# A change to a kernel

A Trainium2 kernel in raw Bass. Each change is traced through the code before it is run; then its result is given, and at the end why.

## The inputs

From the reference program:

~~~python
D_MODEL = 1024
BATCH = 1
SEQ = 512
DEPTH = 1
CTX_LEN = 256
GRID_W = 64
GDN_HEADS = 4
GDN_HEAD_DIM = 128
GDN_WIDTH = GDN_HEADS * GDN_HEAD_DIM
CONV_W = 5
CHUNK = 64
ROPE_BASE = 10000.0
NA_HEADS = 8
NA_HEAD_DIM = 64
NA_WIDTH = NA_HEADS * NA_HEAD_DIM
NA_ROWS = 8
NA_COLS = 16
MIX_WIDTH = GDN_WIDTH + NA_WIDTH
IN_COLS = 4 * GDN_WIDTH + 4 * GDN_HEADS + 3 * NA_WIDTH
N_EXPERTS = 16
CAPACITY_FACTOR = 2
D_EXPERT = 1024
EPS = 1e-6
DEPTH_2 = 2
N_META = 16
D_MIX = D_MODEL
D_POOL = D_MIX // 4
D_CONV = D_MIX // 4
D_RET = D_MIX - D_POOL - D_CONV
POOL_WINDOWS = (2, 4, 8, 16)
N_POOL_GROUPS = len(POOL_WINDOWS)
POOL_GROUP = D_POOL // N_POOL_GROUPS
CONV_WIDTH = 31
RET_HEADS = 4
RET_HEAD_DIM = D_RET // RET_HEADS
D_FF = ((8 * D_MODEL // 3 + 63) // 64) * 64
D_IN = D_POOL + 2 * D_CONV + 4 * D_RET
DEEPNORM_ALPHA = (2.0 * DEPTH_2) ** 0.25
DEEPNORM_BETA = (8.0 * DEPTH_2) ** -0.25
LN_EPS = 1e-5
_drawn_inputs = setup_inputs
def setup_inputs(seed=0):
    out = dict(first_inputs(seed))
    for name, value in second_inputs(seed + 1).items():
        if name != "x":
            out[name + "_2"] = value
    return out
def setup_inputs(seed=0):
    import zlib
    import numpy as np
    out = dict(_drawn_inputs(seed))
    spreads = {}
    factors = {'b_mod': 3.33,
     'norm_ffn': 2.715,
     'a_log': 3.447,
     'gdn_norm': 3.768,
     'na_rpb': 8.0,
     'pool_scale_2': 5.206,
     'conv_db_2': 8.0,
     'conv_ln_g_2': 6.159,
     'conv_ln_b_2': 8.0,
     'ret_gn_g_2': 5.336}
    for name, (base, spread) in spreads.items():
        noise = np.random.default_rng([zlib.crc32(name.encode()), seed]).standard_normal(out[name].shape)
        drawn = base * np.exp(spread * noise) if base else spread * noise
        out[name] = __import__('jax').numpy.asarray(drawn.astype(out[name].dtype))
    for name, factor in factors.items():
        out[name] = (out[name] * factor).astype(out[name].dtype)
    return out
~~~

## The kernel

This version passes the check below. Parts that the changes do not touch are left out, as marked.

~~~python
import numpy as np
import concourse.bass as bass
from concourse import mybir
from contextlib import ExitStack
F32 = mybir.dt.float32
F32R = mybir.dt.float32r
U32 = mybir.dt.uint32
ALU = mybir.AluOpType
ACT = mybir.ActivationFunctionType
AX = mybir.AxisListType
P = 128
D = 1024
# ... lines 13 to 32 left out
L = T + NMETA
LH = L // 2
DFF = 2752
FT = -(-DFF // P)
W13C = FT // 2
GROUPS = [(0, 7), (7, 7), (14, FT - 14)]
# ... lines 39 to 116 left out
    out, at = {}, 0
# ... lines 118 to 123 left out
        self.arena, self.at, self.end, self.base = arena, start, end, base
# ... lines 125 to 142 left out
        at = sorted(s.num for s in self.held)
# ... lines 144 to 156 left out
def build(nc, A, out):
    with ExitStack() as ctx:
        def sem(name):
            return ctx.enter_context(nc.semaphore(name))
        TOTAL = 53100
# ... lines 162 to 167 left out
        E = dict(nc=nc, A=A, out=out, sem=sem, arena=arena, PS=PS, slots=slots, arrived=arrived,
                 used=used, TOTAL=TOTAL, arena_at=arena_at,
                 low=nc.alloc_sbuf_tensor_at("low", [P, RING * SLOT], F32, offset=arena_at))
        HIGH = RING * SLOT
# ... lines 172 to 174 left out
        E["rows"] = nc.dram_tensor("mod_rows", (2, D), F32, kind="Internal").ap()
# ... lines 176 to 181 left out
    sem = PhaseSems(nc)
# ... lines 183 to 186 left out
    B.at = RING * SLOT + HT_AT
# ... lines 188 to 194 left out
    B.at = ht_at + DK * NT * P
# ... lines 196 to 411 left out
def attention(E, V):
    nc, A, arena, PS, slots = (E[k] for k in ("nc", "A", "arena", "PS", "slots"))
    sem = V["sem"]
# ... lines 415 to 479 left out
    def split_low(dve, n, m):
        dve.wait_ge(wh, CHT * (n - MODR) + m + 1)
        nc.vector.tensor_tensor(slice_of(w_lo(n), m), slice_of(slot_of(n), m), slice_of(w_hi, m).bitcast(F32), ALU.subtract).then_inc(wl, 1)
# ... lines 483 to 490 left out
    with nc.Block("na_project") as block:
# ... lines 492 to 599 left out
        def _(dve):
# ... lines 601 to 607 left out
            for k in LO_V:
                dve.wait_ge(h_sb, KORD.index(k) + 1)
                nc.vector.tensor_tensor(hg_lo[:, k, :], hg[:, k, :], hg_hi[:, k, :].bitcast(F32), ALU.subtract).then_inc(hl_v, 1)
# ... lines 611 to 613 left out
            for g in range(len(groups)):
# ... lines 615 to 618 left out
                if g == 2:
                    for half in range(2):
                        dve.wait_ge(ch_a, half + 1)
                        ks = slice(4 * half, 4 * half + 4)
                        nc.vector.tensor_tensor(hc_lo[:, ks, :], hc[:, ks, :], hc_hi[:, ks, :].bitcast(F32), ALU.subtract).then_inc(cl_v, 1)
                first, second = mod_step(g)
                if second is not None:
# ... lines 626 to 636 left out
                if first is not None:
# ... lines 638 to 643 left out
        def _(pool):
            for k in LO_P:
                pool.wait_ge(h_sb, KORD.index(k) + 1)
                nc.gpsimd.tensor_tensor(hg_lo[:, k, :], hg[:, k, :], hg_hi[:, k, :].bitcast(F32), ALU.subtract).then_inc(hl_p, 1)
# ... lines 648 to 677 left out
    sem = attend_sem
# ... lines 679 to 687 left out
    def values(a, t):
        if t < TCT:
            return nv[:, t, :]
        t -= TCT
        if 0 < a < 3:
            return nvs_b if a - 1 + t == 2 else nvs_a[:, a - 1 + t, :]
        return (nv[:, TCT + t, :], None, None, nv[:, TCT + 2 + t, :])[a]
    with nc.Block("na_attend") as block:
        @block.sync
        def _(sp):
            V["sem"].clear(sp)
# ... lines 699 to 710 left out
        def _(pe):
            for i in range(N + LAG + 1):
# ... lines 713 to 740 left out
                if 0 <= j < N:
# ... lines 742 to 751 left out
                    for t in range(TCT + 2):
                        for e in range(2):
                            h = 2 * hp + e
                            last = nc.tensor.matmul(PS[e * DN:(e + 1) * DN, 7, 0:P], values(a, t)[:, h * DN:(h + 1) * DN],
# ... lines 756 to 758 left out
        def _(dve):
            for i in range(N + LAG + 2):
# ... lines 761 to 778 left out
                if i == N + 1:
                    n = MODR + 3
                    dve.wait_ge(ah, 1)
                    nc.vector.tensor_tensor(slice_of(w_lo(n), 0), slice_of(slot_of(n), 0), slice_of(w_hi, 0).bitcast(F32), ALU.subtract).then_inc(al, 1)
# ... lines 783 to 827 left out
    V["sem"].release()
# ... lines 829 to 834 left out
def delta_rule(E, V):
    nc, A, arena, PS, slots = (E[k] for k in ("nc", "A", "arena", "PS", "slots"))
    sem = PhaseSems(nc)
# ... lines 838 to 865 left out
        sem(x) for x in ("tk_ps", "tk_sb", "sq_sb", "ss_sb", "nrm_ready", "nrm_sqrt", "tok_ready", "pad_zero"))
# ... lines 867 to 890 left out
    def split_low(dve, gi):
# ... lines 892 to 894 left out
        nc.vector.tensor_tensor(slice_of(w_lo(n), m), slice_of(slot_of(n), m), slice_of(w_hi, m).bitcast(F32), ALU.subtract).then_inc(gw, 1)
# ... lines 896 to 933 left out
    NS, NLEV_X = NLEV, NLEV - 1
# ... lines 935 to 944 left out
    (g_sb, k_sb, dm_sb, am_sb, x0_sb, de_sb, ae_sb, lt_sb, vn_sb, o_cp, l_sb, xt0_sb, a_sb, x_sb, xt_sb, at_sb, s_sb, o_add,
     ks_sb, qs_sb, r_sb, sg_sb) = ([sem(f"{x}{d}") for d in range(2)] for x in (
         "g_sb", "k_sb", "dm_sb", "am_sb", "x0_sb", "de_sb", "ae_sb", "lt_sb", "vn_sb", "o_cp", "l_sb", "xt0_sb", "a_sb",
# ... lines 948 to 956 left out
    def spread_decay(pool, s):
        for d in range(2):
# ... lines 959 to 961 left out
            nc.gpsimd.tensor_tensor(B[d]["GD"], spread(g[:, t, d * HG:d * HG + HG], P), over(C[STRICT_G[d]], HG),
                                    ALU.mult).then_inc(g_sb[d], 1)
# ... lines 964 to 999 left out
    def decay(pe, s):
        for d in range(2):
            if s >= 2:
                pe.wait_ge(ks_sb[d], s - 1)
            pe.wait_ge(g_sb[d], s + 1)
# ... lines 1005 to 1650 left out
def experts(E, V):
    nc, A, arena, PS, slots = (E[k] for k in ("nc", "A", "arena", "PS", "slots"))
    sem = PhaseSems(nc)
# ... lines 1654 to 1702 left out
        sem(x) for x in ("ht_ps", "ht_sb", "lg_ps", "lg_ready", "aff_e", "aff_done", "aft_ps", "aft_sb", "code_done",
                         "ct_ps", "code_zero"))
    def load_expert_chunk(sp, n, s):
        sp.dma_start(slots[s], A["wts"][bass.ds(W1N + RING * n + s, 1), :, :].rearrange("a p n -> (a p) n")).then_inc(arrived[s], 16)
    with nc.Block("route") as block:
# ... lines 1708 to 1733 left out
        def _(pool):
            for x in (2, 3):
                pool.wait_ge(oh_a, 5 + x)
                nc.gpsimd.tensor_tensor(out_part(out_lo[1], x), out_raw(1, x), out_part(out_hi[1], x).bitcast(F32), ALU.subtract).then_inc(ol_p, 1)
# ... lines 1738 to 1844 left out
        def _(dve):
# ... lines 1846 to 1866 left out
            def out_low(hf, x):
                dve.wait_ge(oh_a, 4 * hf + x + 1)
                nc.vector.tensor_tensor(out_part(out_lo[hf], x), out_raw(hf, x), out_part(out_hi[hf], x).bitcast(F32), ALU.subtract).then_inc(ol_v, 1)
            def tile_low(t):
                dve.wait_ge(yh_a, 2 - t)
                nc.vector.tensor_tensor(of_tile(y_lo, t), of_tile(yT, t), of_tile(y_hi, t).bitcast(F32), ALU.subtract).then_inc(yl_v, 1)
# ... lines 1873 to 1890 left out
            nc.vector.tensor_tensor(aff, lg, spread(m4, NE), ALU.subtract).then_inc(lg_ready, 1)
# ... lines 1892 to 1926 left out
    GATE, UP = [HI, LO], [LO, HI]
# ... lines 1928 to 1938 left out
    with nc.Block("experts") as block:
# ... lines 1940 to 2106 left out
        def _(dve):
# ... lines 2108 to 2133 left out
            def pair(i, last=False):
# ... lines 2135 to 2154 left out
                for half in range(2):
                    dve.wait_ge(yh_sb, 2 * i + (half + 1))
                    lo, hi = half * 512, (half + 1) * 512
                    nc.vector.tensor_tensor(ye_lo[:, lo:hi], ye[:, lo:hi], ye_hi[:, lo:hi].bitcast(F32), ALU.subtract).then_inc(yl_sb, 1)
# ... lines 2159 to 2192 left out
ITEM = D // 2
FROM = (0, 1, 0, 2, None, 3, 1)
SUMMED = {4: 1, 3: 2, 2: 3, 6: 4}
CSIZE, PIECES = [], []
eighth = 0
PAIR = 3 * P
PLAIN = 7
PAIR_ORDER = (0, 1, 3, 2, 5, 4, PLAIN, 6)
ITEM_AT, SET_WIDTH = [], []
def add_chunk(pieces):
    global eighth
    at = 0
    for n, room in pieces:
        if room in (7, 8):
            size = ITEM if room == 7 else PAIR
            ITEM_AT.append({})
            SET_WIDTH.append(size)
            for x in range(7) if room == 7 else PAIR_ORDER:
                ITEM_AT[-1][x] = len(PIECES)
                start, m = (4 * PAIR, 2 * P) if x == PLAIN else (size * (FROM[x] or 0), size)
                PIECES.append((len(CSIZE), at + start, m, eighth % 8, (len(ITEM_AT) - 1, x)))
                eighth += 1
        else:
            while eighth % 2 or eighth % 8 + abs(room) > 8 or (room < 0 and eighth % 8 != 6):
                eighth += 1
            PIECES.append((len(CSIZE), at, n, eighth % 8, None))
# ... lines 2219 to 2226 left out
for kind in ("ffn", "mixer", "ffn"):
    assert eighth % 8 == 0
    if kind == "ffn":
        for f0, nf in GROUPS:
# ... lines 2231 to 2242 left out
            add_chunk([BOTH])
        for _ in range(2):
            add_chunk([SINGLE] * 2)
NS = len(PIECES)
NSETS = len(ITEM_AT)
SETS = NSEVEN + 2 * NPAIR
S_FFN = 6 + 7 * NSEVEN + 1 + 2 * NPAIR * 8 + DK
S_MIX = S_FFN
# ... lines 2251 to 2257 stand in the diff
def second_block(E):
    nc, A, PS, arrived = (E[k] for k in ("nc", "A", "PS", "arrived"))
    HIGH = RING * SLOT
    low, high = E["low"], E["high"]
    slots = [low[:, s * SLOT2:(s + 1) * SLOT2] for s in range(RAW)]
    sem = E["sem"]
    o2, n2 = offsets(table2())
    B, tab, res, lnin = E["high_map"], E["tab2"], E["res"], E["lnin"]
# ... lines 2266 to 2271 left out
    B.at = -(-B.at // 8) * 8
# ... lines 2273 to 2277 left out
    B.at = -(-B.at // 8) * 8
    g_at = B.at
    GF = max(nf for _, nf in GROUPS)
    g_hi, g_lo = f32r("g_hi", g_at, GF, L), f32r("g_lo", g_at + GF * L, GF, L)
    GD = 6
# ... lines 2283 to 2294 left out
    key_sum = Map(low, s1_at, M2.at).take(ITEM)
    g_32 = Map(high, g_at + GF * L, E["TOTAL"], HIGH).take(GF, L)
# ... lines 2297 to 2311 left out
    def bank(b, h=None):
        return PS[:, b:b + 2, 0:LH] if h is None else PS[:, b + h, 0:LH]
# ... lines 2314 to 2317 left out
    def sums(b, fin):
        return PS[:, b, :] if fin else bank(b)
    def part(ap, h):
        return ap if h is None else ap[:, h * LH:(h + 1) * LH]
    class Sig:
        def __init__(self, name, per, first=0):
            self.sem, self.per, self.first = sem(name), per, first
        def wait(self, eng, l, n):
            eng.wait_ge(self.sem, n if l is None else l * self.per + (self.first + n))
    class LnSig:
        def __init__(self, name, per, first=None):
            self.per, self.sig = per, Sig(name, 3 * per, per if first is None else first)
            self.sem = self.sig.sem
        def wait(self, eng, l, uu, n):
            self.sig.wait(eng, l, n if l is None else uu * self.per + n)
# ... lines 2333 to 2338 left out
    FIRST_ORDER = ([("hi", 0, k, (0,)) for k in range(5)] + [("sums", 1), ("hi", 0, 5, (0,))] + [("hi", 0, k, (1,)) for k in range(6)] +
# ... lines 2340 to 2351 left out
    def halved(l, uu):
        return l is not None and not last_norm(l, uu)
    def summed(eng, l, uu, m, h=None):
        if l is None:
# ... lines 2356 to 2361 left out
    def centred(eng, l, uu, k, h=None):
        order = TO_CENTRE[None if l is None else halved(l, uu)]
# ... lines 2364 to 2367 left out
    def quads(b, at, x, first, last, mean="mean_d", js=range(4)):
# ... lines 2369 to 2388 left out
    def ln_half_pe(pe, l, uu, work):
        for kind, k, *h in [(*w, None)[:3] for w in work]:
# ... lines 2391 to 2399 left out
            elif kind == "rest":
                centred(pe, l, uu, k, h)
                last = quads(R_BANK, 256, res[:, k, :], k == 4, k == DK - 1, js=range(4) if h is None else (2 * h, 2 * h + 1))
                if k == DK - 1:
                    last.then_inc(ln_ep.sem, 1)
            elif kind == "square":
                ln_q.wait(pe, l, uu, SQUARED.index((k, h)) + 1)
                last = quads(S_BANK, 0, sqT[:, k, :], k == 0, k == DK - 1, js=range(4) if h is None else (2 * h, 2 * h + 1))
# ... lines 2408 to 2415 left out
    def ln_pe(pe, l, uu, at):
# ... lines 2417 to 2436 left out
        if at == "end" and l is None:
# ... lines 2438 to 2448 left out
    def ln_gain(l, uu):
        return lnin[:, 0:DK] if l is None else pr["ln_g"][:, uu * DK:(uu + 1) * DK]
    def ln_shift(l, uu):
        return lnin[:, DK:] if l is None else pr["ln_b"][:, uu * DK:(uu + 1) * DK]
    def params(eng, l, uu):
        if l is not None and uu == 0:
            par_in.wait(eng, l, 16)
    def ln_dve(dve, l, uu, evacuate):
        def minus(k):
            return nc.vector.tensor_tensor(halves(res[:, k, :]), halves(res[:, k, :]), bank(C_BANK), ALU.subtract)
# ... lines 2459 to 2461 left out
        def half_minus(h, k):
            x = part(res[:, k, :], h)
            nc.vector.tensor_tensor(x, x, PS[:, E_BANK[h], 0:LH], ALU.subtract)
# ... lines 2465 to 2467 left out
        def variance(h):
# ... lines 2469 to 2472 left out
            nc.vector.scalar_tensor_tensor(vq[r, :], PS[r, S_BANK, 0:QN], LN_EPS, dsq[r, :], ALU.add, ALU.subtract).then_inc(ln_e.sem, 1)
# ... lines 2474 to 2477 left out
        if l is None:
# ... lines 2479 to 2549 left out
    def ln_act(act, l, uu, split):
# ... lines 2551 to 2583 left out
        if l is None:
# ... lines 2585 to 2625 left out
    def ln_pool(pool, l, uu, split):
        if last_norm(l, uu):
            return
        def low(h, k):
            ln_f.wait(pool, l, uu, h * DK + k + 1)
            nc.gpsimd.tensor_tensor(part(h_lo[:, k, :], h), part(hT[:, k, :], h), part(h_hi[:, k, :], h).bitcast(F32),
                                    ALU.subtract).then_inc(ln_lp.sem, 1)
        if l is not None:
            split(0)
            split(1)
        for k in range(DK):
            if l is not None and k == 3:
                split(2)
            low(0, k)
        if l is not None:
# ... lines 2641 to 2647 left out
    w_h, w_lv, w_lp = Sig("w_h", NS), Sig("w_lv", sum(ON_VECTOR)), Sig("w_lp", NS - sum(ON_VECTOR))
# ... lines 2649 to 2651 left out
    def landed(eng, l, c):
        eng.wait_ge(arrived[c % RAW], 16 * (base + c // RAW + 1) if l is None else
                    l * (16 * LAYC // RAW) + 16 * (base + c // RAW + 1))
    def piece(i):
        c, at, n, e, x = PIECES[i % NS]
        s = slice(e * ITEM, e * ITEM + n)
        raw = key_sum[:, 0:n] if x and x[1] == 4 else slots[c % RAW][:, at:at + n]
        return c + (LAYC if i >= NS else 0), raw, w_hi[:, s], w_lo[:, s]
    def eighths(i):
        _, _, n, e, _ = PIECES[i % NS]
        return {x % 8 for x in range(e, e + -(-n // ITEM))}
    def split_act(act, l, i):
# ... lines 2664 to 2668 left out
        if occupant is not None and (l is not None or i > 3):
            product_done, n = last_product[occupant]
            product_done.wait(act, l, n)
        f, x = PIECES[i % NS][4] or (0, 0)
        if x in SUMMED:
            ws_sb.wait(act, l, 4 * f + SUMMED[x])
        nc.scalar.activation(hi, raw, ACT.Copy).then_inc(w_h.sem, 1)
    def split_pool(pool, l, i):
        if ON_VECTOR[i % NS]:
            return
        _, raw, hi, lo = piece(i)
        w_h.wait(pool, l, i + 1)
        if i % NS in LAST_DOWN:
            n, r = (GROUPS[-1][1] - 1) * P, slice(P // 2, P)
            nc.gpsimd.drain()
            nc.gpsimd.tensor_tensor(hi[r, n:], raw[r, n:], hi[r, n:].bitcast(F32), ALU.subtract)
            nc.gpsimd.drain()
            raw, hi, lo = raw[:, 0:n], hi[:, 0:n], lo[:, 0:n]
        nc.gpsimd.tensor_tensor(lo, raw, hi.bitcast(F32), ALU.subtract).then_inc(w_lp.sem, 1)
    def split_vector(dve, l, i):
        _, raw, hi, lo = piece(i)
        w_h.wait(dve, l, i + 1)
        nc.vector.tensor_tensor(lo, raw, hi.bitcast(F32), ALU.subtract).then_inc(w_lv.sem, 1)
    def low_done(eng, l, i):
        more, j = divmod(i, NS)
        w_l = w_lv if ON_VECTOR[j] else w_lp
        w_l.wait(eng, l, more * w_l.per + sum(x == ON_VECTOR[j] for x in ON_VECTOR[:j + 1]))
    def blocks_of(q):
        c, at, n = PIECES[ITEM_AT[q][0]][0:3]
        return c, n, [slots[c % RAW][:, at + n * x:at + n * (x + 1)] for x in range(4)]
    def weight_sum_1(dve, l, q):
        c, n, (a11, a12, a21, a22) = blocks_of(q)
        landed(dve, l, c)
        if q:
            low_done(dve, l, ITEM_AT[q - 1][4])
            ws_sb.wait(dve, l, 4 * q - 1)
        elif l:
            low_done(dve, l - 1, ITEM_AT[-1][4])
            ws_sb.wait(dve, l - 1, 4 * NSETS - 1)
        nc.vector.tensor_tensor(key_sum[:, 0:n], a21, a22, ALU.add).then_inc(ws_sb.sem, 1)
    def weight_sum_3(dve, l, q):
        c, n, (a11, a12, a21, a22) = blocks_of(q)
        ws_sb.wait(dve, l, 4 * q + 1)
        nc.vector.tensor_tensor(a21, a11, a21, ALU.subtract).then_inc(ws_sb.sem, 1)
    def weight_sum_2(dve, l, q):
        c, n, (a11, a12, a21, a22) = blocks_of(q)
        low_done(dve, l, ITEM_AT[q][0])
        ws_sb.wait(dve, l, 4 * q + 2)
        nc.vector.tensor_tensor(a11, key_sum[:, 0:n], a11, ALU.subtract).then_inc(ws_sb.sem, 1)
    def weight_sum_4(dve, l, q):
        c, n, (a11, a12, a21, a22) = blocks_of(q)
        low_done(dve, l, ITEM_AT[q][1])
        ws_sb.wait(dve, l, 4 * q + 3)
        nc.vector.tensor_tensor(a12, a12, a11, ALU.subtract).then_inc(ws_sb.sem, 1)
# ... lines 2723 to 2736 left out
    def first_three(pe, l, uu, i, fin=False):
# ... lines 2738 to 2745 left out
        for kind, h, *at in FIRST_ORDER:
# ... lines 2747 to 2762 left out
            elif late and kind == "sums":
# ... lines 2764 to 2767 left out
    UP = 7
    up_ps, sl_sb, g_sb, gh_sb, gl_sb = Sig("up_ps", 2 * UP), *(Sig(x, 2 * FT) for x in ("sl_sb", "g_sb", "gh_sb", "gl_sb"))
# ... lines 2770 to 2775 left out
    def tile_set(w, f):
        return w * SETS + f - F_SEVEN[0] + NPAIR * sum(f >= f0 + nf for f0, nf in GROUPS)
    def pair_set(w, g, p):
        return tile_set(w, sum(GROUPS[g]) - 1) + 1 + p
    PAIR_STEPS = [(0, 0), (0, 1)]
    PAIR_OUT = [(0, "x1")]
    for p in range(NPAIR):
        PAIR_STEPS += [(p, 3), (p, 2)] + [(p + 1, 0)] * (p + 1 < NPAIR) + [(p, 5), (p, 4)] + [(p + 1, 1)] * (p + 1 < NPAIR) + [(p, PLAIN), (p, 6)]
        PAIR_OUT += [(p, "y4"), (p, "x3")] + [(p + 1, "x1")] * (p + 1 < NPAIR) + [(p, x) for x in ("x5", "z", "y", "w", "x")]
    OUT_OF = {"x1": (0, 0, 0, 0), "z": (2, PLAIN, 0, 0), "x3": (0, 2, 1, 0), "y": (1, PLAIN, 1, 0), "y4": (1, 3, 1, 1), "x5": (0, 4, 1, 1),
              "w": (3, PLAIN, 1, 1), "x": (0, 6, 0, 1)}
# ... lines 2787 to 2789 left out
    t1_sb, t2_sb, t3_sb, t4_sb = (Sig(x, 4 * (GD // 2)) for x in ("t1_sb", "t2_sb", "t3_sb", "t4_sb"))
    t1h_sb, t3h_sb, t24h_sb = (Sig(x, 4 * (GD // 2)) for x in ("t1h_sb", "t3h_sb", "t24h_sb"))
    t1l_sb, t3l_sb, t24l_sb = (Sig(x, 4 * (GD // 2)) for x in ("t1l_sb", "t3l_sb", "t24l_sb"))
    def paired_group(g):
        return g < len(GROUPS) - 1
    def group_of(f):
        return next(g for g, (f0, nf) in enumerate(GROUPS) if f0 <= f < f0 + nf)
    def in_pairs(f):
        g = group_of(f)
        return paired_group(g) and f - GROUPS[g][0] < GD
    def sum_at(w, g, k):
        return (2 * w + g) * (GD // 2) + k
# ... lines 2802 to 2805 left out
    def pair_bank(g, p, b):
        return 4 * ((GROUPS[g][0] + GD - 1 + p) % 2) + b
# ... lines 2808 to 2821 left out
    def g_full(f, f0):
        return g_32[:, f - f0, :]
    def hidden_sums(dve, l, w, fin):
        ln_lp.wait(dve, l, 2 * w - 1, 2 * DK)
        h0, h1 = tokens_of(0, fin), tokens_of(1, fin)
        b11, b12, b21, b22 = hT[:, 0:4, h0], hT[:, 0:4, h1], hT[:, 4:8, h0], hT[:, 4:8, h1]
        nc.vector.tensor_tensor(b11, b12, b11, ALU.subtract).then_inc(ts_sb.sem, 1)
        nc.vector.drain()
        nc.vector.tensor_tensor(b12, b22, b12, ALU.subtract).then_inc(ts_sb.sem, 1)
        nc.vector.drain()
        nc.vector.tensor_tensor(b22, b22, b11, ALU.subtract).then_inc(ts_sb.sem, 1)
        nc.vector.drain()
        nc.vector.tensor_tensor(b21, b21, b22, ALU.subtract).then_inc(ts_sb.sem, 1)
# ... lines 2835 to 2845 left out
    def hidden_sums_low(dve, l, w, fin):
        for n, x in enumerate(SUM_ORDER):
# ... lines 2848 to 2850 left out
            for hi in sum_high(x, fin):
                m = hi.shape[1]
                last = nc.vector.tensor_tensor(t_lo[:, at:at + m, ts], hT[:, at:at + m, ts], hi.bitcast(F32), ALU.subtract)
                at += m
            last.then_inc(tl_sb.sem, 1)
    def seven_pe(pe, l, w, g, f0, f, fin):
        s, n = seventh(w, f), width(fin)
        x, y, z = (4 * (f % 2) + b for b in range(3))
        if f - f0 >= 2:
# ... lines 2860 to 2862 left out
            else:
                g_sb.wait(pe, l, w * FT + f - 1)
        else:
            pair_taken(pe, l, w, g - 1, 2 + f - f0, "x")
        for i, (b, of) in enumerate(((x, (0, 0)), (z, (4, 0)), (x, 2), (y, 3), (x, 1), (y, 4), (x, (4, 1)))):
# ... lines 2868 to 2871 left out
            wt = [v.rearrange("p (k n) -> p k n", n=P) for v in weights(pe, l, ITEM_AT[tile_set(w, f)][i])]
# ... lines 2873 to 2883 left out
    def pairs_pe(pe, l, w, g, fin):
        f0, nf = GROUPS[g]
        h0, h1, n = tokens_of(0, fin), tokens_of(1, fin), width(fin)
        def operands(x, k):
            if x == 0:
                return g_hi[:, k, h0], b_lo[:, k, h0]
            if x == 1:
                return g_hi[:, 3 + k, h0], b_lo[:, 3 + k, h0]
            if x == 6:
                return g_hi[:, 3 + k, h1], b_lo[:, 3 + k, h1]
            if x == 4:
                return g_hi[:, k, h1], g_lo[:, k, h0]
            if x == 3:
                return b_lo[:, k, h1], g_lo[:, k, h1]
            h = h1 if x == 2 else h0
# ... lines 2899 to 2903 left out
        for p, x in PAIR_STEPS:
            bank_x, bank_y, bank_z, bank_w = (pair_bank(g, p, b) for b in range(4))
            wt = [v.rearrange("p (k n) -> p k n", n=P) for v in weights(pe, l, ITEM_AT[pair_set(w, g, p)][x])]
# ... lines 2907 to 2914 left out
            elif p == 0 and x == 3:
                t3l_sb.wait(pe, l, sum_at(w, g, 2) + 1)
            elif p == 0 and x in (2, 5):
                t24l_sb.wait(pe, l, sum_at(w, g, 2) + 1)
            elif p == 0 and x == 4:
                t1l_sb.wait(pe, l, sum_at(w, g, 2) + 1)
# ... lines 2921 to 2926 left out
            elif x == PLAIN:
                if p == 0:
                    gl_sb.wait(pe, l, w * FT + f0 + nf)
                for b, m, h in ((bank_w, 1, h1), (bank_z, 0, h0), (bank_y, 1, h0)):
                    last = three(b, [v[:, m, :] for v in wt], (g_hi[:, GD, h], g_lo[:, GD, h]), b == bank_w, True)
                pair_taken(pe, l, w, g, p, "x5")
                last = three(bank_x, [v[:, 0, :] for v in wt], (g_hi[:, GD, h1], g_lo[:, GD, h1]), False, False)
            if x != PLAIN:
# ... lines 2935 to 2938 left out
    def ffn_pe(pe, l, w):
        i = w * S_FFN2
        fin = final(l, w)
        for g, (f0, nf) in enumerate(GROUPS):
            d0 = w * DN
            for f in range(f0, f0 + nf):
# ... lines 2945 to 2951 left out
                for z in range(2 if f < FT - 1 else 1):
# ... lines 2953 to 2955 left out
                    if f - f0 >= 2:
                        (g_sb if z else sl_sb).wait(pe, l, w * FT + f - 1)
# ... lines 2958 to 2969 left out
            for m, h in units:
# ... lines 2971 to 2978 left out
                for mm, f in [(m, f) for f in range(nf - paired)] + ([(0, nf - 1), (1, nf - 1)] if paired and m else []):
                    wm = held if mm == 0 else wt
                    if m == 0 and f == 0 and h is None:
# ... lines 2982 to 2985 left out
                    last = product(2 * (mm % apart), [x[:, f, :] for x in wm], (g_hi[:, f, :], g_lo[:, f, :]), f == 0, f == nf - 1, fin,
                                   range(2) if h is None else (h,), **(dict(pairs=STACKED) if f0 + f == FT - 1 else {}))
# ... lines 2988 to 2994 left out
    def ffn_act(act, l, w):
        i = w * S_FFN2
        fin = final(l, w)
        h0, h1 = tokens_of(0, fin), tokens_of(1, fin)
        down = [i + S_FFN - DK + m for m in range(DK)]
        def item(f, x):
            split_act(act, l, ITEM_AT[tile_set(w, f)][x])
        def pair_item(g, p, x):
            split_act(act, l, ITEM_AT[pair_set(w, g, p)][x])
        def gate_copy(f, f0):
            g_sb.wait(act, l, w * FT + f + 1)
            src = g_full(f, f0) if f < FT - 1 else gs[:, f % 2, :]
            ts = h0 if in_pairs(f) and f - f0 < 3 else slice(NMETA if fin else 0, L)
            nc.scalar.activation(g_hi[:, f - f0, ts], src[:, ts], ACT.Copy).then_inc(gh_sb.sem, 1)
        def first_sum_high(g, k):
            t1_sb.wait(act, l, sum_at(w, g, k) + 1)
            nc.scalar.activation(g_hi[:, k, h1], g_32[:, k, h0], ACT.Copy).then_inc(t1h_sb.sem, 1)
        def third_sum_high(g, k):
            t3_sb.wait(act, l, sum_at(w, g, k) + 1)
            nc.scalar.activation(b_lo[:, k, h1], g_32[:, k, h1], ACT.Copy).then_inc(t3h_sb.sem, 1)
        def other_sums_high(g, k):
            t2_sb.wait(act, l, sum_at(w, g, k) + 1)
            t4_sb.wait(act, l, sum_at(w, g, k) + 1)
            nc.scalar.activation(toks(t24_hi[k], fin), toks(g_32[:, 3 + k, :], fin), ACT.Copy).then_inc(t24h_sb.sem, 1)
# ... lines 3019 to 3027 left out
        def seven(g, f0, nf, f):
# ... lines 3029 to 3036 left out
            if before is not None and before < 3:
                after[5].append((first_sum_high, g, before))
            elif before is not None:
# ... lines 3040 to 3050 left out
            if f == F_SEVEN[0]:
                g_sb.wait(act, l, w * FT + f - 1)
# ... lines 3053 to 3056 left out
            if f == F_SEVEN[0]:
                g_sb.wait(act, l, w * FT + f)
            kept(f, 3, gs[:, 0, h0], 0)
# ... lines 3060 to 3063 left out
            kept(f, 5, gs[:, 0, h1], 0)
            c11_sb.wait(act, l, seventh(w, f) + 1)
            nc.scalar.activation(g_full(f, f0)[:, h0], g_full(f, f0)[:, h0], ACT.Silu)
# ... lines 3067 to 3077 left out
        for g, (f0, nf) in enumerate(GROUPS):
            for f in range(f0, f0 + nf):
# ... lines 3080 to 3095 left out
                if f >= 2:
                    g_sb.wait(act, l, n - 1)
                if f < FT - 1:
                    nc.scalar.activation(toks(gs[:, f % 2, :], fin), sums(4 * (f % 2), fin), ACT.Silu).then_inc(sl_sb.sem, 1)
                else:
                    nc.scalar.activation(toks(gs[64:128, f % 2, :], fin), sums(4, fin)[0:64], ACT.Silu).then_inc(sl_sb.sem, 1)
# ... lines 3102 to 3118 left out
                for p in range(1, NPAIR):
                    for x in PAIR_ORDER:
                        pair_item(g, p, x)
                for x in range(7):
                    item(f0 + nf, x)
            else:
                for x in range(3, DK):
                    split_act(act, l, down[x])
# ... lines 3127 to 3139 stand in the diff
            nc.gpsimd.tensor_tensor(g_lo[:, k, h0], g_32[:, k, h0], g_hi[:, k, h1].bitcast(F32), ALU.subtract).then_inc(t1l_sb.sem, 1)
        def third_sum_low(g, k):
            t3h_sb.wait(pool, l, sum_at(w, g, k) + 1)
            nc.gpsimd.tensor_tensor(g_lo[:, k, h1], g_32[:, k, h1], b_lo[:, k, h1].bitcast(F32), ALU.subtract).then_inc(t3l_sb.sem, 1)
        def other_sums_low(g, k):
            t24h_sb.wait(pool, l, sum_at(w, g, k) + 1)
            nc.gpsimd.tensor_tensor(toks(g_lo[:, 3 + k, :], fin), toks(g_32[:, 3 + k, :], fin), toks(t24_hi[k].bitcast(F32), fin),
                                    ALU.subtract).then_inc(t24l_sb.sem, 1)
        first = w * S_FFN2
        for i in range(first + 4, first + 6):
            split_pool(pool, l, i)
        for x in range(7):
            split_pool(pool, l, ITEM_AT[tile_set(w, F_SEVEN[0])][x])
        for g, (f0, nf) in enumerate(GROUPS):
            for f in range(max(f0, F_SEVEN[0]), min(f0 + nf, FT - 1)):
                last = f == f0 + nf - 1
                if f + 1 == FT - 1:
                    continue
                at = [i for i in sorted(ITEM_AT[pair_set(w, g, 0) if last else tile_set(w, f + 1)].values()) if not ON_VECTOR[i]]
                sums = paired_group(g) and f - 1 - f0 in range(3, GD)
# ... lines 3160 to 3180 stand in the diff
            split_pool(pool, l, i)
    def ffn_dve(dve, l, w):
        fin = final(l, w)
        h0, h1, wide = tokens_of(0, fin), tokens_of(1, fin), width(fin)
        def low_item(f, *xs):
            for x in xs:
                split_vector(dve, l, ITEM_AT[tile_set(w, f)][x])
        def pair_low(g, p, x):
            split_vector(dve, l, ITEM_AT[pair_set(w, g, p)][x])
        def gate_low(f, f0):
            gh_sb.wait(dve, l, w * FT + f + 1)
            j = f - f0
            src = g_full(f, f0) if f < FT - 1 else gs[:, f % 2, :]
            dst = b_lo[:, j, :] if in_pairs(f) else g_lo[:, j, :]
            ts = h0 if in_pairs(f) and j < 3 else slice(NMETA if fin else 0, L)
            nc.vector.tensor_tensor(dst[:, ts], src[:, ts], g_hi[:, j, ts].bitcast(F32), ALU.subtract).then_inc(gl_sb.sem, 1)
            if not in_pairs(f):
                return
            gl_sb.wait(dve, l, w * FT + f + 1)
            g = group_of(f)
# ... lines 3201 to 3208 stand in the diff
            nc.vector.tensor_tensor(toks(g_full(f, f0), fin), toks(g_full(f, f0), fin), toks(gs[:, 0, :], fin), ALU.mult).then_inc(g_sb.sem, 1)
        def seven(g, f0, nf, f):
            s = seventh(w, f)
            alone = f == f0 + nf - 1 or f + 1 not in F_SEVEN
            to_pairs = alone and paired_group(g)
            followed = f > f0 and f - 1 in F_SEVEN
            q = tile_set(w, f) + 1
            if not alone or to_pairs:
                weight_sum_1(dve, l, q)
            if followed:
                gated(f - 1, f0)
            elif f == F_SEVEN[0]:
                gate_low(f - 1, f0)
# ... lines 3222 to 3227 stand in the diff
            sv_sb.wait(dve, l, 4 * s + 1)
            nc.vector.tensor_tensor(g_full(f, f0)[:, h0], PS[:, 4 * (f % 2) + 2, 0:wide], gs[:, 1, 0:wide], ALU.add).then_inc(c11_sb.sem, 1)
            if followed:
# ... lines 3231 to 3237 stand in the diff
                low_item(f + 1, 3, 4)
            sv_sb.wait(dve, l, 4 * s + 4)
            nc.vector.tensor_tensor(gs[:, 0, h1], gs[:, 0, h1], gs[:, 1, LH:LH + wide], ALU.add)
            sv_ps.wait(dve, l, 7 * s + 6)
            nc.vector.tensor_tensor(gs[:, 0, h0], PS[:, 4 * (f % 2) + 1, 0:wide], gs[:, 0, h0], ALU.add).then_inc(c21_sb.sem, 1)
            if not alone:
                low_item(f + 1, 6)
# ... lines 3245 to 3250 stand in the diff
                if f in F_SEVEN:
                    seven(g, f0, nf, f)
                    continue
                if f == 0:
                    hidden_sums(dve, l, w, fin)
                    hidden_sums_low(dve, l, w, fin)
                    weight_sum_1(dve, l, tile_set(w, 3))
                    weight_sum_3(dve, l, tile_set(w, 3))
# ... lines 3259 to 3267 left out
                if f < FT - 1:
                    nc.vector.tensor_tensor(toks(g_full(f, f0), fin), toks(x, fin), sums(4 * (f % 2) + 2, fin), ALU.mult).then_inc(g_sb.sem, 1)
                else:
                    nc.vector.tensor_tensor(toks(x[0:64], fin), toks(x[64:128], fin), sums(4, fin)[64:128], ALU.mult)
                    nc.vector.drain()
                    nc.vector.tensor_tensor(toks(x[64:128], fin), toks(x[64:128], fin), sums(4, fin)[64:128], ALU.mult).then_inc(g_sb.sem, 1)
                if f != 2:
                    gate_low(f, f0)
            def pair_out(p, name):
# ... lines 3277 to 3284 left out
                x = res[:, 2 * p + m, (h0, h1)[h]]
                nc.vector.scalar_tensor_tensor(x, PS[:, pair_bank(g, p, b), 0:wide], 0.5, x, ALU.mult, ALU.add).then_inc(dv_sb.sem, 1)
            def evacuate(m, h=None):
                dn_ps.wait(dve, l, w * DN + (m if h is None else UNITS.index((m, h))) + 1)
                if h is not None:
                    x = part(res[:, m, :], h)
                    nc.vector.scalar_tensor_tensor(x, bank(2 * (m % 2), h), 0.5, x, ALU.mult, ALU.add).then_inc(dn_sb.sem, 1)
                    return
                nc.vector.scalar_tensor_tensor(toks(res[:, m, :], fin), sums(2 * (m % 2), fin), 0.5, toks(res[:, m, :], fin),
                                               ALU.mult, ALU.add).then_inc(dn_sb.sem, 1)
            if paired_group(g):
                f = f0 + nf
                pair_out(0, "x1")
# ... lines 3298 to 3303 stand in the diff
                    weight_sum_3(dve, l, q)
                    if more:
                        pair_out(p + 1, "x1")
# ... lines 3307 to 3319 stand in the diff
    units = ([("xp", t, "a") for t in range(2)] + [(k, t, e) for t in range(2) for k, e in (("ca", "v"), ("cg", "a"))] +
             [(k, t, "v") for t in range(RH) for k in "qk"] + [("v", t, "a") for t in range(10)] +
             [("g", 0, "a"), ("cm", 0, "v"), ("g", 1, "a"), ("cq", 0, "v"), ("g", 2, "a"), ("cb", 0, "v"), ("g", 3, "a")] +
             [("pw", t, "a") for t in range(2)] + [("pool", t, "a") for t in range(2)])
    place = {(kind, t): w for w, (kind, t, _) in enumerate(units)}
    double = [0, 1, 2, 3, 0, 3] + [1, 0] * 9 + [1, 0, 2, 3, 1, 0, 2, 3, 0, 1, 2]
    assert len(double) == len(units)
# ... lines 3327 to 3366 left out
    for w in range(2):
# ... lines 3368 to 3370 left out
        for g, (f0, nf) in enumerate(GROUPS):
# ... lines 3372 to 3380 left out
    def mix_pe(pe, l):
# ... lines 3382 to 3442 left out
        def values(h):
            st_sb.wait(pe, l, 4 * h + 4)
            if h:
                ro_sb.wait(pe, l, h)
                gq_sb.wait(pe, l, h)
            else:
                taken(pe, l, "pool", 1)
            vc_sb.wait(pe, l, 5 + 5 * (h // 2))
            for hf in range(2):
                lo, hi = hf * LH, (hf + 1) * LH
                parts = [i for i, s in enumerate(SEEN_AT) if s < hi]
                for i in parts:
                    a = max(SEEN_AT[i], lo)
                    c = KEY_COL[i] + a - SEEN_AT[i]
                    last = nc.tensor.matmul(PS[:, 4 + hf, a - lo:LH], v[:, i, h * P:(h + 1) * P], sT[h % 2][:, c:c + hi - a],
                                            start=(i == 0), stop=(i == parts[-1]))
            last.then_inc(ro_ps.sem, 1)
# ... lines 3460 to 3479 left out
        values(0)
        scores(2)
        taken(pe, l, "pw", 0)
        values(1)
# ... lines 3484 to 3486 left out
        values(2)
# ... lines 3488 to 3490 left out
        values(3)
# ... lines 3492 to 3507 left out
        for m, h in UNITS[2:]:
# ... lines 3509 to 3511 left out
            for k in range(DK):
                last = product(OUT_BANK[m], [x[:, part_of, k, :] for x in wt], (y_hi[:, k, :], y_lo[:, k, :]), k == 0, k == DK - 1, False,
                               range(2) if h is None else (h,))
# ... lines 3515 to 3593 left out
    def mix_pool(pool, l):
        nc.gpsimd.tensor_tensor(xp[:, 0, 0:16], C["cnt"][:, 0:16], C["cnt"][:, 0:16], ALU.subtract)
# ... lines 3596 to 3598 left out
        for i in range(4, 8):
            split_pool(pool, l, S_MIX + i)
        for i in range(8):
# ... lines 3602 to 3604 left out
            if i % 2:
                split_pool(pool, l, S_MIX + 8 + i // 2)
        for t in range(2):
# ... lines 3608 to 3610 left out
            for step in range(2 if t == 0 else 4):
                nc.gpsimd.tensor_tensor(dst[:, 2 * sh:], src[:, 2 * sh:], src[:, sh:544 - sh], ALU.add)
                nc.gpsimd.drain()
                src, sh, dst = dst, 2 * sh, (r if dst is s else s)
# ... lines 3615 to 3619 left out
            nc.gpsimd.tensor_tensor(yp[:, t, :], yp[:, t, :], x[:, 16:544], ALU.subtract)
            nc.gpsimd.drain().then_inc(yp_sb.sem, 1)
            split_pool(pool, l, S_MIX + 12 + t)
        def mixed_lo(k):
            yh_sb.wait(pool, l, k + 1)
            nc.gpsimd.tensor_tensor(y_lo[:, k, :], ymix[k], y_hi[:, k, :].bitcast(F32), ALU.subtract).then_inc(yl_p.sem, 1)
        split_pool(pool, l, S_OUT - 1)
        split_pool(pool, l, S_OUT)
        for k in range(4):
            mixed_lo(k)
        split_pool(pool, l, S_OUT + 1)
        for k in range(4, DK - 1):
            mixed_lo(k)
        for i in range(S_OUT + 2, S_FFN2):
            split_pool(pool, l, i)
    def mix_dve(dve, l):
# ... lines 3636 to 3681 left out
        for t in range(2):
            nc.vector.tensor_tensor(halves(acc[:, t, :]), halves(acc[:, t, :]), bank(b), ALU.subtract).then_inc(cc_sb.sem, 1)
# ... lines 3684 to 3735 left out
        nc.vector.tensor_tensor(y_lo[:, DK - 1, :], ymix[DK - 1], y_hi[:, DK - 1, :].bitcast(F32), ALU.subtract).then_inc(yl_v.sem, 1)
        def evacuate(m, h=None):
            wo_ps.wait(dve, l, UNITS.index((m, h)) + 1)
            ah_sb.wait(dve, l, DK + m + 1)
            if h is None:
# ... lines 3741 to 3753 left out
    with nc.Block("layers") as block:
        @block.sync
        def _(sp):
            for n in range(RAW, NL * LAYC):
                l0, c0 = divmod(n - RAW, LAYC)
                for v, w_l in ((True, w_lv), (False, w_lp)):
                    sp.wait_ge(w_l.sem, l0 * w_l.per + sum(p[0] <= c0 and x == v for p, x in zip(PIECES, ON_VECTOR)))
# ... lines 3761 to 3811 left out
        def _(pool):
            for z in range(4):
                split_pool(pool, None, z)
            ln_pool(pool, None, 0, None)
            for l in range(NL):
                ffn_pool(pool, l, 0)
                ln_pool(pool, l, 0, lambda z: split_pool(pool, l, S_MIX + z))
                mix_pool(pool, l)
                ln_pool(pool, l, 1, lambda z: split_pool(pool, l, S_FFN2 + z))
                ffn_pool(pool, l, 1)
                ln_pool(pool, l, 2, lambda z: split_pool(pool, l, NS + z))
# ... lines 3823 to 3849 left out
def lay_out_layers(f, w):
# ... lines 3851 to 3854 left out
    for l in range(NL):
        at = LAYC * l
        for kind, name in enumerate(("ffn1", "ffn2")):
# ... lines 3858 to 3867 left out
            for f0, nf in GROUPS:
# ... lines 3869 to 3890 left out
def lay_out_second(f, a):
    a["tab2"] = np.concatenate(list(table2().values()), 1)
# ... lines 3893 to 3907 left out
def lay_out(I):
# ... lines 3909 to 3922 left out
    a = {"wts": w, "wts2": w2, "wmod": mods[MODR:], "tab1": np.concatenate(list(table1().values()), 1)}
# ... lines 3924 to 3941 left out
        at = toe[:, :, NCOL * t:NCOL * (t + 1), KCOL[t]:KCOL[t] + KEYS // ROWS][:, rel]
# ... lines 3943 to 3965 left out
~~~

## The check

Each version is built for the chip and then run in the instruction-level simulator with its race detector on. The run must end, and the outputs must be finite and agree with the reference within bounds. A version can fail by a data race, a semaphore race, a deadlock, NaN or inf, wrong values, a read of memory that it has not written, or a refusal by the build. The simulator fills memory that was never written with NaN and refuses most reads of bytes that still belong to an earlier tile.

## Change 1, to the kernel above

~~~diff
--- before.py
+++ after.py
@@ -2251,7 +2251,7 @@
 S_FFN2 = NS - S_FFN
 assert eighth % 8 == 0
 assert len(CSIZE) == LAYC and LAYC % RAW == 0 and NSETS == 2 * SETS
-ON_VECTOR = [p[4] is not None and p[4][1] in ((1, *SUMMED) if SET_WIDTH[p[4][0]] == ITEM else (1, 2)) for p in PIECES]
+ON_VECTOR = [p[4] is not None and p[4][1] in ((1, *SUMMED) if SET_WIDTH[p[4][0]] == ITEM else range(PLAIN)) for p in PIECES]
 PARS, NPAR = offsets({k: np.zeros((1, n)) for k, n in [
     ("ln_g", 24), ("ln_b", 24), ("pool_scale", 2), ("conv_db", 2), ("conv_g", 2), ("conv_b", 2), ("gn", 4), ("dw", 2 * CW),
     ("pool_w", 2 * P), ("pw", 2 * 256)]})
@@ -3127,13 +3127,6 @@
     def ffn_pool(pool, l, w):
         fin = final(l, w)
         h0, h1 = tokens_of(0, fin), tokens_of(1, fin)
-        def third_sum(g, k):
-            g_sb.wait(pool, l, w * FT + GROUPS[g][0] + 3 + k + 1)
-            t1_sb.wait(pool, l, sum_at(w, g, k) + 1)
-            nc.gpsimd.tensor_tensor(g_32[:, k, h1], g_32[:, 3 + k, h1], g_32[:, k, h1], ALU.subtract).then_inc(t3_sb.sem, 1)
-        def fourth_sum(g, k):
-            t2_sb.wait(pool, l, sum_at(w, g, k) + 1)
-            nc.gpsimd.tensor_tensor(g_32[:, 3 + k, h0], g_32[:, 3 + k, h0], g_32[:, 3 + k, h1], ALU.subtract).then_inc(t4_sb.sem, 1)
         def first_sum_low(g, k):
             t2_sb.wait(pool, l, sum_at(w, g, k) + 1)
             t1h_sb.wait(pool, l, sum_at(w, g, k) + 1)
@@ -3160,21 +3153,15 @@
                 k = f - 4 - f0
                 split_pool(pool, l, at[0])
                 if sums:
-                    third_sum(g, k)
-                    fourth_sum(g, k)
-                for i in at[1:-3]:
-                    split_pool(pool, l, i)
-                if sums:
                     third_sum_low(g, k)
                     first_sum_low(g, k)
-                for i in at[max(1, len(at) - 3):]:
+                for i in at[1:]:
                     split_pool(pool, l, i)
                 if sums:
                     other_sums_low(g, k)
             if paired_group(g):
                 for p in range(1, NPAIR):
-                    for i in sorted(ITEM_AT[pair_set(w, g, p)].values()):
-                        split_pool(pool, l, i)
+                    split_pool(pool, l, ITEM_AT[pair_set(w, g, p)][PLAIN])
                 for x in range(7):
                     split_pool(pool, l, ITEM_AT[tile_set(w, f0 + nf)][x])
         for i in range(first + S_FFN - DK - 1, first + S_FFN):
@@ -3201,8 +3188,13 @@
             if j < 3:
                 nc.vector.tensor_tensor(g_32[:, j, h0], g_32[:, j, h1], g_32[:, j, h0], ALU.subtract).then_inc(t1_sb.sem, 1)
             else:
-                t3_sb.wait(dve, l, sum_at(w, g, j - 3) + 1)
+                n = sum_at(w, g, j - 3) + 1
+                t1_sb.wait(dve, l, n)
+                nc.vector.tensor_tensor(g_32[:, j - 3, h1], g_32[:, j, h1], g_32[:, j - 3, h1], ALU.subtract).then_inc(t3_sb.sem, 1)
+                t3_sb.wait(dve, l, n)
                 nc.vector.tensor_tensor(g_32[:, j, h1], g_32[:, j, h1], g_32[:, j - 3, h0], ALU.subtract).then_inc(t2_sb.sem, 1)
+                t2_sb.wait(dve, l, n)
+                nc.vector.tensor_tensor(g_32[:, j, h0], g_32[:, j, h0], g_32[:, j, h1], ALU.subtract).then_inc(t4_sb.sem, 1)
         def gated(f, f0):
             sl_sb.wait(dve, l, w * FT + f + 1)
             c21_sb.wait(dve, l, seventh(w, f) + 1)
@@ -3222,6 +3214,8 @@
                 low_item(f, 6)
             if not alone or to_pairs:
                 weight_sum_3(dve, l, q)
+                if to_pairs:
+                    pair_low(g, 0, 0)
                 split_vector(dve, l, ITEM_AT[q][1])
                 weight_sum_2(dve, l, q)
             sv_ps.wait(dve, l, 7 * s + 2)
@@ -3231,7 +3225,9 @@
                 gate_low(f - 1, f0)
             if to_pairs:
                 weight_sum_4(dve, l, q)
+                pair_low(g, 0, 3)
                 pair_low(g, 0, 2)
+                pair_low(g, 0, 5)
             elif not alone:
                 low_item(f + 1, 2)
                 weight_sum_4(dve, l, q)
@@ -3245,6 +3241,9 @@
             else:
                 gated(f, f0)
                 gate_low(f, f0)
+                if to_pairs:
+                    pair_low(g, 0, 4)
+                    pair_low(g, 0, 6)
         for g, (f0, nf) in enumerate(GROUPS):
             for f in range(f0, f0 + nf):
                 n = w * FT + f
@@ -3298,6 +3297,8 @@
                 for p in range(NPAIR):
                     more = p + 1 < NPAIR
                     q = pair_set(w, g, p) + 1
+                    if more:
+                        pair_low(g, p + 1, 0)
                     weight_sum_1(dve, l, q)
                     pair_out(p, "y4")
                     pair_out(p, "x3")
@@ -3307,13 +3308,20 @@
                     split_vector(dve, l, ITEM_AT[q][1])
                     weight_sum_2(dve, l, q)
                     pair_out(p, "x5")
+                    if more:
+                        pair_low(g, p + 1, 3)
                     weight_sum_4(dve, l, q)
                     split_vector(dve, l, ITEM_AT[q][2])
                     for name in ("z", "y", "w"):
                         pair_out(p, name)
-                    if not more:
+                    if more:
+                        pair_low(g, p + 1, 5)
+                        pair_low(g, p + 1, 4)
+                    else:
                         low_item(f, 3)
                     pair_out(p, "x")
+                    if more:
+                        pair_low(g, p + 1, 6)
                 low_item(f, 4, 6)
             else:
                 ln_dve(dve, l, 2 * w, evacuate)
~~~

### Trace

1. Hunks in order.
 - `ON_VECTOR`: in `PAIR`-width sets, pieces 0 to 6 go to the Vector engine instead of 1 and 2. This changes the counts of `w_lv` and `w_lp`.
 - `ffn_pool`: `third_sum` and `fourth_sum` are removed (`g_32`, `t3_sb`, `t4_sb`).
 - Pool tile loop: both sums are dropped and the order becomes `at[0]`, `third_sum_low` and `first_sum_low`, `at[1:]`, `other_sums_low`. For `p >= 1` only `PLAIN` is split.
 - `gate_low`: third and fourth sums are added on Vector, with waits on `t1_sb`, `t3_sb`, `t2_sb`.
 - `seven`: adds `pair_low` 0, then 3 and 5, then 4 and 6 for pair set 0.
 - Pair loop: adds `pair_low(g, p + 1, ...)` for 0, 3, 5, 4, 6. `low_item(f, 3)` moves to the else branch.

2. Does every piece still have exactly one splitter? `range(PLAIN)` is 0..6, so a pair set has seven Vector pieces and one Pool piece. Pair set 0 on Vector: 0, the existing `ITEM_AT[q][1]`, 3, 2, 5, 4, 6. Set p+1: `pair_low` 0, existing 1, 3, existing 2, 5, 4, 6. On Pool, set 0 leaves `at = [PLAIN]`, split by `at[0]`; later sets name `PLAIN`. Tile sets keep 1, 2, 3, 4, 6 on Vector and 0, 5 on Pool, so `at` has two entries and `at[1:]` covers the second. Nothing is split twice or missed.

3. `low_done` counts Vector pieces up to index j, so issue order must be piece order. `PAIR_ORDER` is 0, 1, 3, 2, 5, 4, 7, 6; without 7 it is 0, 1, 3, 2, 5, 4, 6, exactly the order in step 2. Set p ends with `pair_low(g, p + 1, 6)` at the end of the previous iteration, and the next trip opens with piece 0 of the following set. In the last trip q is the set of tile `f0 + nf`, with 1, 2, 3, 4, 6 in order. Pool gives `PLAIN` of each set, then the tile set. Both counts stay sound, including for the loader's wait, which sums the same list.

4. Does the Vector queue wait for its own later instruction? `weight_sum_2` waits for piece 0 of q. In `seven`, `pair_low(g, 0, 0)` stands above it; in the pair loop, piece 0 is at the top. `weight_sum_4` waits for piece 1, split before it. `weight_sum_1(q)` waits for piece 4 of set q-1: at p = 0 that is piece 4 of set 0, issued at the end of `seven`; at a middle p it was issued in trip p-1; at the last p, in trip NPAIR-2. No self-wait.

5. Do the in-place weight sums spoil a raw operand? `FROM` gives piece 0 block a11, 3 block a21, 5 a22, 6 a12. Piece 3 reads a21 after `weight_sum_3`: `split_vector` waits `w_h`, and `split_act` first waits `ws_sb` at 4f + 2. Piece 2 waits for 4f + 3, piece 6 for 4f + 4, piece 4 for 4f + 1. a11 is overwritten only after `low_done` of piece 0, and `key_sum` only after piece 4 of the earlier set. Read-after-write on the same engine is covered here by semaphores; the Trainium skill's VectorE page says that its per-op DRAIN does not suffice.

6. Could a new `w_h` wait close a cycle in the pair loop? Set p+1 piece n reuses the eighth of set p piece n. At the top of trip p, `pair_out(p, "x1")` is finished, so product (p, 0) is done and ScalarE can split (p+1, 0). Earlier ScalarE pieces (p, PLAIN) and (p, 6) reuse eighths whose products precede the previous `pair_out(.., "x")`. `pair_low` 3 follows `y4`, whose step is (p, 3). Pieces 5 and 4 follow `x5` (step 4), and piece 6 follows `x` (step 6). On the PE, (p+1, 0) needs the low issued at the top, and (p+1, 1) needs the low issued before `x5`. `pair_out` keeps its `PAIR_OUT` order. No cycle.

7. Set 0 inside `seven`: pair index n reuses the eighth of the piece eight back. Index 4 (piece 5) meets piece 3 of tile f, index 6 (`PLAIN`) piece 5, index 7 piece 6; all are tile products that need none of the pair steps. A non-alone tile requires index 4 of its next set at the same place, `low_item(f + 1, 3, 4)`. The ScalarE placement of these items is partly left out (3029 to 3077), so an unseen line cannot be excluded; the printed waits show no cycle. Pool now waits for index 6 before `third_sum_low(g, 2)`. The printed users of `t3l_sb`, `t1l_sb` and `t24l_sb` are the later PE pair steps, so `PLAIN` does not depend on them.

8. Moved sums, first at j = 3, k = 0, group 0, w = 0: n = 1. `t1_sb >= 1` orders the read of the old `g_32[:, 0, h1]` and the write of its h0. The third sum writes `g_32[:, 0, h1]`; `t3_sb >= 1` orders its read of `g_32[:, 3, h1]` before the second sum overwrites that. `t2_sb >= 1` precedes the fourth, which reads the new h1. j = 5 gives n = 3; group 1 with w = 1 gives `sum_at` 9 to 11 of 12. The values are the same formulas. Each of t1 to t4 has one incrementing engine, in ascending order.

9. Which waits left with the Pool sums? The `g_sb` wait: on Vector, `gate_low` waits `gh_sb`, and `gate_copy` waited `g_sb` first. The `gate_low` read of `g_32` is closed by `gl_sb.wait(dve, l, w * FT + f + 1)`. ScalarE's copies for j < 3 touch h0 only, so writing h1 meets no reader there.

10. `g_32` and `g_lo` both begin at `g_at + GF * L`, so the Pool lows write in place. `third_sum_low` waits `t3h_sb`, behind `t3_sb`. `first_sum_low` waits `t2_sb`, whose instruction was the last reader of `g_32[:, k, h0]`, and `t1h_sb`. `other_sums_low` waits `t24h_sb`, behind both `t2_sb` and `t4_sb`. The ordering is carried by these waits.

11. `w_lo` eighths change writer from Pool to Vector. The new write follows `w_h`, for which ScalarE waited on the former occupant's product, which used the former low. Operands are SBUF tensors of 384 columns on a legal engine; no space grows.

12. No fault is found. The riskiest access is the second sum writing `g_32[:, j, h1]` while the third reads it, closed by `t3_sb.wait(dve, l, n)`; the residual risk is the unseen ScalarE order in step 7. The forecast is a pass.

Verdict before the run: it passes the check (chance of passing: 85 in 100).

### Result

The version passed the check. It also gave the right result on a Trainium2 chip.

## Why change 1 passed

A near version deadlocked:

~~~text
DeadlockException: Deadlock detected!
simulate(): machine quiescent with 21 timeline(s) still parked — deadlock:
  core 0 I-10327: parked on SemWait { wait: SyncWait { sync_type: semaphore, id: 240, ant_name: Some("w_lv"), wait_mode: sem_ge_imm, wait_value: Some(28), wait_reg: None }, receive_overhead_ns: 12 }
  core 0 I-26966: parked on SemWait { wait: SyncWait { sync_type: semaphore, id: 238, ant_name: Some("ws_sb"), wait_mode: sem_ge_imm, wait_value: Some(23), wait_reg: None }, receive_overhead_ns: 8 }
[cut]
~~~

From that version to this one:

~~~diff
--- before.py
+++ after.py
@@ -3298,4 +3298,6 @@
                     more = p + 1 < NPAIR
                     q = pair_set(w, g, p) + 1
+                    if more:
+                        pair_low(g, p + 1, 0)
                     weight_sum_1(dve, l, q)
                     pair_out(p, "y4")
@@ -3304,5 +3306,4 @@
                     if more:
                         pair_out(p + 1, "x1")
-                        pair_low(g, p + 1, 0)
                     split_vector(dve, l, ITEM_AT[q][1])
                     weight_sum_2(dve, l, q)
~~~

The easiest place to break was the pair loop, where Vector now makes the low part of piece 0 of the next pair set. `PAIR_STEPS` puts `(p + 1, 0)` before the PE steps of p that follow, and that product needs this low. `PAIR_OUT` has Vector take "x1" of p + 1 after that product. So the low must be issued before `pair_out(p + 1, "x1")`. Here `pair_low(g, p + 1, 0)` opens the trip and does so.

The near version issues it just after that `pair_out`. Recounted for `l` = 0, `w` = 0: tiles 3 to 6 give 4 × 5 = 20 Vector lows and pair set 0 gives 7, so low 28 is piece 0 of pair set 1, the set with index 5. The parked `w_lv` wait for 28 is likely the PE before step (1, 0); Vector likely waits in `pair_out(1, "x1")` for that product, a parked line that is cut. The `ws_sb` wait for 23 = 4 × 5 + 3 is likely ScalarE at piece 2 of set 5, held by the `weight_sum_2` that Vector never reaches.

The rule comes from the code: a wait's producer must not stand behind the consumer's result on one queue.

The trace in hindsight. The forecast was right. Step 6 decided it: "(p+1, 0) needs the low issued at the top" is the very dependence whose violation stopped the near version, and its order was worked out from `PAIR_STEPS` and the loop. Step 7 rested in part on left-out ScalarE lines; the passing simulator run and the correct result on a Trainium2 chip settle that doubt for this version. Step 12 named the `g_32` sums as the riskiest access, and they closed as stated; the near version's failure lay in the pair loop of step 6 instead.

To carry over. When work that feeds the PE moves from Pool into Vector's queue, check that each low part is issued before the Vector instruction that waits for the product using it, and count the semaphore values across the sets.
